# A change to a kernel

A Trainium2 kernel in Tile. Each change is traced through the code before it is run; then its result is given, and at the end why.

## The inputs

From the reference program:

~~~python
D_MODEL = 2048
BATCH = 1
SEQ = 256
DEPTH = 1
HEAD_DIM = 128
A_Q_HEADS = 8
A_KV_HEADS = 2
A_GROUP = A_Q_HEADS // A_KV_HEADS
A_HALF_WINDOW = 128
A_BLOCK = 128
B_PATTERNS = ((128, 1), (512, 4), (2048, 16))
B_N_GROUPS = len(B_PATTERNS)
B_HEADS_PER_GROUP = 4
B_HEADS = B_N_GROUPS * B_HEADS_PER_GROUP
B_BLOCK = 64
N_BUCKETS = 32
MAX_DISTANCE = 1024
N_BIAS_HEADS = A_Q_HEADS + B_HEADS
A_Q_W = A_Q_HEADS * HEAD_DIM
A_KV_W = A_KV_HEADS * HEAD_DIM
B_W = B_HEADS * HEAD_DIM
B_OUT_W = B_HEADS_PER_GROUP * HEAD_DIM
IN_PROJ_W = A_Q_W + 2 * A_KV_W + 3 * B_W + 2 * D_MODEL
D_FF = 11 * D_MODEL // 4
CONV_WIDTH = 3
PLE_DIM = 256
RMS_EPS = 1e-6
NEG_INF = -1e30
kernel_name = "hybrid_gated_window_dilated_encoder"
_drawn_inputs = setup_inputs
def setup_inputs(seed: int = 0) -> dict:
    key = jax.random.key(seed)
    ks = jax.random.split(key, 20)
    f32 = jnp.float32
    def nrm(k, shape, scale):
        return jax.random.normal(k, shape, f32) * scale
    def gain(k, shape):
        return 1.0 + 0.05 * jax.random.normal(k, shape, f32)
    return {
        "x": nrm(ks[0], (BATCH, SEQ, D_MODEL), 1.0),
        "p": nrm(ks[1], (DEPTH, BATCH, SEQ, PLE_DIM), 1.0),
        "rel_bias_table": nrm(ks[2], (N_BUCKETS, N_BIAS_HEADS), 0.5),
        "attn_norm": gain(ks[3], (DEPTH, D_MODEL)),
        "w_in": nrm(ks[4], (DEPTH, D_MODEL, IN_PROJ_W), D_MODEL ** -0.5),
        "sink_a": nrm(ks[5], (DEPTH, A_Q_HEADS), 0.5),
        "w_branch_a": nrm(ks[6], (DEPTH, A_Q_W, D_MODEL), A_Q_W ** -0.5),
        "w_branch_b": nrm(ks[7], (DEPTH, B_OUT_W, D_MODEL), B_OUT_W ** -0.5),
        "w_out": nrm(ks[8], (DEPTH, D_MODEL, D_MODEL), D_MODEL ** -0.5),
        "ffn_norm": gain(ks[9], (DEPTH, D_MODEL)),
        "w_ffn_gate": nrm(ks[10], (DEPTH, D_MODEL, D_FF), D_MODEL ** -0.5),
        "w_ffn_up": nrm(ks[11], (DEPTH, D_MODEL, D_FF), D_MODEL ** -0.5),
        "conv_w": nrm(ks[12], (DEPTH, CONV_WIDTH, D_FF), CONV_WIDTH ** -0.5),
        "conv_b": nrm(ks[13], (DEPTH, D_FF), 0.02),
        "w_ffn_down": nrm(ks[14], (DEPTH, D_FF, D_MODEL), D_FF ** -0.5),
        "ple_norm": gain(ks[15], (DEPTH, D_MODEL)),
        "w_ple_gate": nrm(ks[16], (DEPTH, D_MODEL, D_MODEL), D_MODEL ** -0.5),
        "w_ple_proj": nrm(ks[17], (DEPTH, PLE_DIM, D_MODEL), PLE_DIM ** -0.5),
        "final_norm": gain(ks[18], (D_MODEL,)),
    }
def setup_inputs(seed=0):
    import zlib
    import numpy as np
    out = dict(_drawn_inputs(seed))
    spreads = {}
    factors = {'attn_norm': 6.223, 'sink_a': 8.0, 'conv_b': 25.226, 'ple_norm': 54.928, 'ffn_norm': 6.725}
    for name, (base, spread) in spreads.items():
        noise = np.random.default_rng([zlib.crc32(name.encode()), seed]).standard_normal(out[name].shape)
        drawn = base * np.exp(spread * noise) if base else spread * noise
        out[name] = __import__('jax').numpy.asarray(drawn.astype(out[name].dtype))
    for name, factor in factors.items():
        out[name] = (out[name] * factor).astype(out[name].dtype)
    return out
~~~

## The kernel

This version passes the check below. Parts that the changes do not touch are left out, as marked.

~~~python
import math
from collections import deque
from contextlib import ExitStack
from functools import partial
import numpy as np
import concourse.bass as bass
import concourse.tile as tile
from concourse import mybir
from concourse._compat import with_exitstack
F32 = mybir.dt.float32
FR = mybir.dt.float32r
AF = mybir.ActivationFunctionType
ALU = mybir.AluOpType
AX = mybir.AxisListType
P = 128
T = 256
D = 2048
KC = D // P
HD = 128
QH, KVH = 8, 2
GRP = QH // KVH
HALF_A = 128
PATTERNS = ((128, 1), (512, 4), (2048, 16))
NG, HG = 3, 4
BH = NG * HG
NH = QH + BH
NBUCK = 32
MAXD = 1024
FF = 11 * D // 4
FC = FF // P
FHALF = FC // 2
EPS = 1e-6
NEG = -1e30
SCALE = HD ** -0.5
PIECE = 16
SUB = 8
AW = 3 * P
BW = T + 1
HALVES = [slice(t * P, (t + 1) * P) for t in range(2)]
TWINS = [slice(t, T, 2) for t in range(2)]
GELU_C = math.sqrt(2.0 / math.pi)
QA, KA, VA = 0, 8, 10
QB, KB, VB = 12, 24, 36
GA, GB = 48, 64
def _bucket(rel):
    half = NBUCK // 2
    exact = half // 2
    n = np.abs(rel)
    side = np.where(rel > 0, half, 0)
    nf = np.maximum(n, 1).astype(np.float64)
    large = exact + (np.log(nf / exact) / math.log(MAXD / exact) * (half - exact)).astype(np.int64)
    return side + np.where(n < exact, n, np.minimum(large, half - 1))
def _plan():
    def project(kind, i, n):
        jobs.append((kind, i, n))
# ... lines 56 to 74 left out
FIRST = 7
START = FIRST + 1
WARM = 8
JOINT = 4
LAG = 2
JOINED = 2
WIDE = 2 * T
_JOBS = _plan()
NA = len(_JOBS)
ALT = "ZsZZsZZs"
GATES = ("sssssYYs", "YsYYsYYs", "YsYYsYYs", "YsYYsYYs")
OUTS = ("ZZsZZsZs", "ZZsZZsZs")
DOWN = ("YYsYsYsYsYs", "ZsZZsZsZsZs")
ORDER = {stage: (0, 2, 1, 3, 5, 4, 6, 7) for stage in ("D0", "D1")}
def _ffn(half):
    jobs = []
    for f in range(FHALF + LAG):
        if f < FHALF:
            jobs.append(("g", half * FHALF + f))
        if f >= LAG:
            jobs.append(("u", half * FHALF + f - LAG))
    return jobs
def _pieces():
    pieces, stages = [], {}
    def blocks(stage, items):
        stages[stage] = range(len(pieces), len(pieces) + len(items) // PIECE)
        for i in range(0, len(items), PIECE):
            pieces.append(("f", items[i:i + PIECE]))
    def quads(stage, n0, n1, pattern, k0=0):
        stages[stage] = range(len(pieces), len(pieces) + len(pattern))
        for i, c in enumerate(pattern):
            pair = ORDER[stage][i] if stage in ORDER else i
            a, b = k0 + 2 * pair, k0 + 2 * pair + 1
            pieces.append((c, [(n1, a), (n1, b), (n0, a), (n0, b)] if c == "Z" else
                           [(n1, a), (n0, a), (n1, b), (n0, b)] if c == "Y" else
                           [(n0, a), (n1, a), (n1, b), (n0, b)]))
    def wide(stage, n, chunks):
        stages[stage] = range(len(pieces), len(pieces) + chunks // 4)
        for k in range(0, chunks, 4):
            pieces.append(("w", [(n, k + i) for i in range(4)]))
# ... lines 115 to 142 left out
_PIECES, _STAGES = _pieces()
_NPIECES = len(_PIECES)
# ... lines 145 to 158 left out
_UNITS, _UNITS_OF = _unit_list()
_FBLOCKS = [(u, o) for p, (kind, _) in enumerate(_PIECES) if kind == "f" for u in _UNITS_OF[p]
            for o in range(_UNITS[u][2] - _UNITS[u][1])]
_LAST_OF = {u: o for u, o in _FBLOCKS}
_EARLY = [0] + list(np.cumsum([_LAST_OF[u] + 1 for u in range(40)]))
STORE = {"w": 40, "v": 16}
RAW = 64
@with_exitstack
def _encoder(ctx: ExitStack, tc, xt, pt, xrow, cols, gainrow, table, onehot, mask, ident_in, wts, out):
    nc = tc.nc
    const = ctx.enter_context(tc.tile_pool(name="const", bufs=1))
    wpool = ctx.enter_context(tc.tile_pool(name="wpool", bufs=1))
    big = ctx.enter_context(tc.tile_pool(name="big", bufs=1))
    dram = ctx.enter_context(tc.tile_pool(name="dram", bufs=1, space=bass.MemoryType.DRAM))
    ps = ctx.enter_context(tc.tile_pool(name="ps", bufs=1, space=bass.MemoryType.PSUM))
    sc = ctx.enter_context(tc.tile_pool(name="sc", bufs=2))
    BANK = {"M2": 0, "M3": 1, "M4": 2, "M1": 3, "M7": 4, "M5": 5, "M6": 6, "P22": 7}
    RING = {"acc": (0, 1, 2), "sp": (3, 4), "pt": (5, 6), "misc": (7,), "e": (0, 1, 2, 3, 5, 6, 4)}
    turns = {"acc": 1}
    def bank(which, *shape):
        if which in RING:
            n = turns.get(which, 0)
            turns[which] = n + 1
            which = RING[which][n % len(RING[which])]
        else:
            which = BANK[which]
        return ps.tile(list(shape) or [P, 2 * T], F32, name="bank", tag="b%d" % which, bufs=1)
    def view(a, offset, *dims):
        return bass.AP(tensor=a.tensor, offset=a.offset + offset, ap=[a.ap[0], *([step, n] for step, n in dims)])
    flat = big.tile([P, KC + KC * T], F32, name="x", tag="R1")
    x = flat[:, KC:].rearrange("p (k t) -> p k t", t=T)
    cl = const.tile([P, 3 * KC + 4 * FC + QH], F32, name="cl")
    nc.scalar.dma_start(flat[:, :KC + T], xt[:, :KC + T])
    ident = const.tile([P, P], F32, name="ident")
    ones = const.tile([P, P], F32, name="ones")
    nc.vector.memset(ones, 1.0)
    mhalf = const.tile([P, 4], F32, name="mhalf")
    nc.vector.memset(mhalf, -0.5)
    warm = const.tile([P, 4], F32, name="warm")
# ... lines 198 to 201 left out
    def gain(i, n):
        n += (i - 1) * KC
        return cl[:, n:n + 1] if i else flat[:, KC + n:KC + n + 1]
    def tap(i, f):
        return cl[:, 3 * KC + i * FC + f:3 * KC + i * FC + f + 1]
# ... lines 207 to 210 left out
    rawt = wpool.tile([P, RAW * P], F32, name="raw")
# ... lines 212 to 214 left out
    def extend(which, pool):
        store[which] = [pool.tile([P, STORE[which] * P], FR, name=which + half) for half in ("h", "l")]
        (pending if taken else free).extend((which, b) for b in range(STORE[which]))
    extend("w", wpool)
    def runs_of(blocks):
        runs = []
        for o, b in enumerate(blocks):
            which, b = b if isinstance(b, tuple) else ("raw", b)
            if runs and runs[-1][0] == which and runs[-1][1] + runs[-1][3] == b:
                runs[-1][3] += 1
            else:
                runs.append([which, b, o, 1])
        return runs
    def load(p, a, b, src):
        mine = raws.setdefault(p, [])
        assert len(mine) == a
        mine += [rawfree.popleft() for _ in range(b - a)]
        for _, at_, o, n in runs_of(mine[a:b]):
            nc.sync.dma_start(rawt[:, at_ * P:(at_ + n) * P], src[:, o * P:(o + n) * P])
    def feed():
        while state["load"] < len(loads):
# ... lines 236 to 238 left out
            else:
# ... lines 240 to 242 left out
                kind = _PIECES[p][0]
                if kind in "ZY" and a in (0, 16):
                    assert adding[p] == 0
                    load(p, a, b, ahead[p][:, a // 16 * WIDE:][:, :WIDE])
                else:
                    load(p, a, b, wts[p][:, a * P:b * P])
            state["load"] += 1
    def sum_ahead(p):
        z = _PIECES[p][0] == "Z"
        ahead[p] = dram.tile([P, (1 + z) * WIDE], F32, name="ahead%d" % p)
        q = [wts[p][:, i * WIDE:(i + 1) * WIDE] for i in range(4)]
        three, two = ahead[p][:, :WIDE], ahead[p][:, z * WIDE:]
        steps = [(two, q[0], None), (two, q[1 + z], ALU.add)]
        if z:
            steps.append((three, two, ALU.bypass))
        steps.append((three, q[2 - z], ALU.add))
        adding[p] = len(steps)
        def step(dst, src, op):
            keep(nc.sync.dma_start(dst, src) if op is None else nc.gpsimd.dma_start(dst, src, accum_op=op))
            adding[p] -= 1
        return [partial(step, *e) for e in steps]
    def quarter(p, o, n=4):
        (_, at_, _, _), = runs_of(raws[p][o:o + n])
        return rawt[:, at_ * P:(at_ + n) * P]
    def sum_of_weights(p):
# ... lines 268 to 270 left out
        else:
            todo = [(4, ALU.subtract), (8, ALU.subtract), (12, ALU.add)]
            if len(runs_of(raws[p][4:12])) == 1:
                q = quarter(p, 4, 8)
                nc.vector.tensor_tensor(q, view(three, 0, (0, 2), (1, WIDE)), q, op=ALU.subtract)
                todo = todo[2:]
        for o, op in todo:
            q = quarter(p, o)
            nc.vector.tensor_tensor(q, three, q, op=op)
    def part_of(u, o, n):
        runs, gone = made[u]
        which, b, first, size = next(r for r in runs if r[2] <= o < r[2] + r[3])
        assert gone <= o and o + n <= first + size
        a = (b + o - first) * P
        return [t[:, a:a + n * P] for t in store[which]]
    def produce():
# ... lines 287 to 292 left out
        for o, e in zip(cuts, cuts[1:]):
# ... lines 294 to 296 left out
            nc.vector.tensor_tensor(lo, src, hi.bitcast(F32), op=ALU.subtract)
        if _PIECES[p][0] in "ZY" and a == 8 and u == _UNITS_OF[p][1]:
            sum_of_weights(p)
        start = left_of.get(p, 0)
        while start + 4 <= done:
            rawfree.extend(raws[p][start:start + 4])
# ... lines 303 to 306 left out
    def pump():
        while not state["early"] and state["unit"] < len(_UNITS):
            p, a, b, _ = _UNITS[state["unit"]]
            if len(free) < b - a:
                break
            produce()
    def weights(u, o, n=1):
        while state["unit"] <= u:
            produce()
        return part_of(u, o, n)
    def drop(u, n=None):
        n = n or len(taken[u])
        for _ in range(n):
            free.append(taken[u].popleft())
            if free[-1] == ("w", STORE["w"] - 1):
                free.extend(pending)
                pending.clear()
        made[u][1] += n
        if not taken[u]:
            del made[u], taken[u]
        pump()
    def block(acc, m, first, last):
        u, o = _FBLOCKS[state["at"]]
        hi, lo = weights(u, o)
        nc.tensor.matmul(acc, hi, m, start=first, stop=False, skip_group_check=True)
        nc.tensor.matmul(acc[:, T:], lo, m[:, :T], start=False, stop=last, skip_group_check=True)
        state["at"] += 1
        if o == _LAST_OF[u]:
            drop(u)
    def unit_blocks(i, todo):
# ... lines 337 to 356 left out
        for k in ks:
            run_due(i, k)
    def products(i, moving, n, accs):
        def todo():
            for k in range(n):
                for acc in accs:
                    yield acc, k, moving(k), k == 0, k == n - 1
        blocks, end = todo(), state["at"] + n * len(accs)
        while state["at"] < end:
            unit_blocks(i, blocks)
        assert next(blocks, None) is None
    def product(i, moving, n, ring):
        acc = bank(ring)
        products(i, moving, n, [acc])
        return acc
    def value_product(i, paired, n):
        accs = [bank("acc") for _ in range(2)]
        per = SUB // n
        for k0 in range(0, KC, per):
            u, o = _FBLOCKS[state["at"]]
            assert o == 0 and _LAST_OF[u] == SUB - 1
            for t, acc in enumerate(accs):
                tokens = (TWINS if paired else HALVES)[t]
                for k in range(k0, k0 + per):
# ... lines 381 to 388 left out
            drop(u)
        return accs
    def thirds(acc, stationary, w, first, last):
        (sh, sl), (wh, wl) = stationary, w
        nc.tensor.matmul(acc, sh, wh, start=first, stop=False)
        nc.tensor.matmul(acc, sh, wl, start=False, stop=False)
        nc.tensor.matmul(acc, sl, wh, start=False, stop=last)
    def part(m, t):
        return [m[:, c + t * P:c + (t + 1) * P] for c in (0, T)]
    def quad_stage(stage, moving, combos=None, tags=("M2", "M3", "M4", "P22")):
        pieces = list(_STAGES[stage])
        accs, left = {}, {}
        held["accs"] = accs
        def acc(name):
            if name not in accs:
                accs[name] = bank(name)
                return accs[name], True
            return accs[name], False
        for p in pieces:
            kind = _PIECES[p][0]
            for name in (list(tags) * 2 if kind == "s" else ["M1", "M7", "M5", "M6", "M2", "M3", "M4"]):
                left[name] = left.get(name, 0) + 1
        def put(name, stationary, w):
            a, first = acc(name)
            left[name] -= 1
            thirds(a, stationary, w, first, left[name] == 0)
        def cut(u, i):
            return weights(u, 4 * i, 4)
        for i, p in enumerate(pieces):
            kind = _PIECES[p][0]
            us = _UNITS_OF[p]
            pair = ORDER[stage][i] if stage in ORDER else i
            if (stage, pair) not in ends:
                a, b = moving(2 * pair), moving(2 * pair + 1)
            if kind == "s":
                final = i == len(pieces) - 1
                for g in range(8):
                    run_due(stage, i, g)
                    t, n, c = (g // 4, g // 2 % 2, g % 2) if final else (g // 2 % 2, g % 2, g // 4)
                    w = cut(us[c], n if c == 0 else 1 - n)
                    put(tags[2 * t + n], part((a, b)[c], t), w)
                    if not final and g % 4 == 3:
                        drop(us[c])
                if final:
                    drop(us[0])
                    drop(us[1])
            else:
                s = combos(pair)
                sums = [(s[:, 0, e], s[:, 1, e]) for e in range(4)]
                m1, m2, m4 = (part(a, 0), part(b, 0), part(b, 1)) if (stage, pair) not in ends else ends[stage, pair]
                if kind == "Z":
                    todo = (("M6", sums[1], 0, 0), ("M3", sums[3], 0, 1), ("M1", m1, 1, 0), ("M2", m2, 1, 1),
                            ("M7", sums[2], 2, 0), ("M4", m4, 2, 1), ("M5", sums[0], 2, 2))
                else:
                    todo = (("M6", sums[1], 0, 0), ("M1", m1, 0, 1), ("M3", sums[3], 1, 0), ("M2", m2, 1, 1),
                            ("M7", sums[2], 2, 0), ("M5", sums[0], 2, 1), ("M4", m4, 2, 2))
                for g, (name, stationary, u, c) in enumerate(todo):
                    run_due(stage, i, g)
                    put(name, stationary, cut(us[u], c))
                    drop(us[u], 4)
        return accs
    def wide_stage(stage, moving, names, joint=1):
        pieces = list(_STAGES[stage])
        accs = [bank(name) for name in names]
        alone = len(pieces) - joint
        for i, span in [(i, 1) for i in range(alone)] + [(alone, joint)]:
            g = 0
            for t in range(2):
                for c in range(4 * span):
                    run_due(stage, i, g)
                    g += 1
                    u = _UNITS_OF[pieces[i + c // 4]][c % 4 // 2]
                    w = weights(u, c % 2 * 4, 4)
                    k = 4 * i + c
                    thirds(accs[t], part(moving(k), t), w, k == 0, k == 4 * len(pieces) - 1)
                    if t and c % 2:
                        drop(u)
        return accs
    keep = tc.keep_in_program_order
    def gather(acc, scale=1.0, u=None, keep=lambda ins: ins):
        t = sc.tile([P, T], F32, name="t")
        keep(nc.scalar.activation(t, acc[:, T:], AF.Copy, scale=scale))
        if u is None:
            u = sc.tile([P, T], F32, name="u")
        if scale == 1.0:
            nc.vector.tensor_tensor(u, acc[:, :T], t, op=ALU.add)
        else:
            nc.vector.scalar_tensor_tensor(u, acc[:, :T], scale, t, op0=ALU.mult, op1=ALU.add)
        return u
    def halves(dst, src):
        nc.scalar.activation(dst[:, :T], src, AF.Copy)
        nc.vector.tensor_tensor(dst[:, T:], src, dst[:, :T].bitcast(F32), op=ALU.subtract)
    def gained(dst, src, g):
        nc.scalar.activation(dst[:, :T], src, AF.Copy, scale=g)
        nc.vector.scalar_tensor_tensor(dst[:, T:], src, g, dst[:, :T].bitcast(F32),
                                       op0=ALU.mult, op1=ALU.subtract)
    def sums(total, columns):
        s = bank("misc", P, len(columns))
        for c, tokens in enumerate(columns):
            keep(nc.tensor.matmul(s[:, c:c + 1], total[:, tokens], ones[:, :1], start=True, stop=True))
        return s
    def root(s, n):
        v = sc.tile([P, n], F32, name="rv")
        nc.vector.tensor_scalar(v, s, 1.0 / D, EPS, op0=ALU.mult, op1=ALU.add)
        r = sc.tile([P, n], F32, name="rr", bufs=4)
        nc.gpsimd.tensor_tensor(r, v, mhalf[:, :n], op=ALU.pow)
        return r
    def diagonal(r):
        dg = sc.tile([P, T], F32, name="rdg", bufs=1)
        for t in range(2):
            nc.vector.tensor_scalar(dg[:, t * P:(t + 1) * P], ident, r[:, t:t + 1], None, op0=ALU.mult)
        return dg
    def spread(key, dg):
        b = bank("misc", P, T)
        nc.tensor.matmul(b, ones, dg, start=True, stop=True)
        rt[key] = sc.tile([P, T], F32, name="rms", bufs=1)
        nc.scalar.activation(rt[key], b, AF.Copy)
    def rms(i, total, key, columns=HALVES):
        def ask():
            rc[key] = root(sums(total, columns), len(columns))
            dg = diagonal(rc[key])
            at(i[1], spread, key, dg)
        at(i[0], ask)
    def spread_sums(pieces, slots):
        last = len(slots) - 10
        for e, p in enumerate(pieces):
            first = e * last // max(len(pieces) - 1, 1)
            for n, step in enumerate(sum_ahead(p)):
                at(slots[first + 3 * n], step)
    due, rt, rc, held = {}, {}, {}, {}
    def at(i, f, *a):
        due.setdefault(i, []).append((f, a))
    def run_due(*i):
        for f, a in due.pop(i, []):
            f(*a)
        if i[0] == "B0" and i[1] < 4:
            for k in range(2):
                run_due(NA + i[1], 2 * i[2] + k)
    att = ExitStack()
    ap_ = att.enter_context(tc.tile_pool(name="att", bufs=2))
    ya = big.tile([P, QH, 2 * T], FR, name="ya")
    yb = {}
    hs = big.tile([P, KC, 2 * T], FR, name="hs", tag="R0")
    tot = ap_.tile([P, T], F32, name="tot", bufs=1)
    oh = ap_.tile([NBUCK, 2 * T], F32, name="oh", tag="near", bufs=1)
    mk = ap_.tile([NH, 2 * T], F32, name="mk", tag="s1", bufs=2)
    tb = ap_.tile([NBUCK, NH], F32, name="tb", tag="k", bufs=7)
# ... lines 536 to 542 left out
    def load_tokens(a, b):
        nc.sync.dma_start(flat[:, KC + a * T:KC + b * T], xt[:, KC + a * T:KC + b * T])
    for step in order:
        if len(step) == 3:
            loads.append(step)
        elif step[0]:
            loads.append(partial(load_tokens, *step))
    for dst, src in ((cl, cols), (ident, ident_in), (oh, onehot), (tb, table), (mk, mask)):
        loads.append(partial(nc.sync.dma_start, dst, src))
    for p in range(FIRST, _NPIECES):
        kind = _PIECES[p][0]
        loads += {"Z": [(p, 0, 4), (p, 4, 16), (p, 16, 20)], "Y": [(p, 0, 4), (p, 4, PIECE)]}.get(kind, [(p, 0, 8), (p, 8, PIECE)])
    feed()
    squares = ap_.tile([P, 4, T], F32, name="squares", tag="s3", bufs=1)
    def square(c):
        q = ap_.tile([P, 4, T], F32, name="sq4", tag="v%d" % (2 + c % 2 * 2), bufs=1) if c else squares
        nc.scalar.activation(q, x[:, 4 * c:4 * c + 4, :], AF.Square)
        if c:
            nc.vector.tensor_tensor(squares, squares, q, op=ALU.add)
    firsts = [bank(tag) for tag in ("acc", "acc", "acc", "sp", "sp", "pt", "pt")]
    turns["acc"] = 1
    ready = done = 0
# ... lines 565 to 577 left out
    def first_gather(i):
        firsts[i] = gather(firsts[i], SCALE if _JOBS[i][0] == "q" else 1.0,
                           ap_.tile([P, T], F32, name="first", tag="k", bufs=7), keep)
# ... lines 581 to 587 left out
    pump()
    b = bank("misc", NH, 2 * T)
    nc.tensor.matmul(b, tb, oh, start=True, stop=True)
    rows = ap_.tile([NH, 2 * T], F32, name="rows", tag="s1", bufs=2)
    keep(nc.vector.tensor_tensor(rows, b, mk, op=ALU.add))
    hold = dram.tile([NH, 2 * T], F32, name="hold")
    nc.sync.dma_start(hold, rows)
    hb = big.tile([P, QH * AW + BH * BW], F32, name="hb", tag="R1")
    hba = hb[:, :QH * AW].rearrange("p (h c) -> p h c", c=AW)
    hbb = hb[:, QH * AW:QH * AW + BH * BW].rearrange("p (h c) -> p h c", c=BW)
    def bias(h0, n):
        if h0 < QH:
            dst, lines = hba[:, h0:h0 + n, :], [[1, P]]
        else:
            dst, lines = hbb[:, h0 - QH:h0 - QH + n, :], [[2, P]]
        nc.sync.dma_start(dst, bass.AP(tensor=hold.tensor, offset=hold.offset + h0 * 2 * T,
                                       ap=lines + [[2 * T, n], [1, dst.shape[-1]]]))
    def paired(a, back=False):
        return view(a, T - 1, (-1, P), (-P, 2)) if back else view(a, 0, (1, P), (P, 2))
    def pairs(a):
        return view(a, 0, (2, P), (1, 2))
    qs, ks, vs = {}, {}, {}
    def thrice(out, stationary, moving, first=True, last=True):
        (sh, sl), (mh, ml) = stationary, moving
        nc.tensor.matmul(out, sh, ml, start=first, stop=False, skip_group_check=True)
        nc.tensor.matmul(out, sl, mh, start=False, stop=False, skip_group_check=True)
        nc.tensor.matmul(out, sh, mh, start=False, stop=last, skip_group_check=True)
    def scores(heads, y):
        n = len(heads)
        wide = T if n == 1 else 2 * T
        s = ap_.tile([P, 2, wide], F32, name="s", tag="s%d" % n, bufs=2 if n == 1 else 1)
        h, k = heads[0]
        sp = bank("sp", P, 2, T)
        for t in range(2):
            thrice(sp[:, t, :], [qs[h][:, c + t * P:c + (t + 1) * P] for c in (0, T)], [ks[k][:, :T], ks[k][:, T:]])
        a, step = (hba[:, h, :], P) if n == 1 else (hbb[:, h - QH, :], 1)
        nc.vector.tensor_tensor(s[:, :, :T], sp, view(a, 0, (step, 2), (1, T)), op=ALU.add)
        if n > 1:
            sp = bank("sp", P, 2, T)
            for g, (h, k) in enumerate(heads[1:]):
                for t in range(2):
# ... lines 629 to 633 left out
        mx = ap_.tile([P, 2], F32, name="mx")
        nc.vector.tensor_reduce(mx, s, axis=AX.X, op=ALU.max)
        nm = ap_.tile([P, 2], F32, name="nm")
        if n == 1:
            sk = sinks[:, y:y + 1]
            nc.vector.tensor_scalar(nm, mx, sk, -1.0, op0=ALU.max, op1=ALU.mult)
        else:
            nc.vector.tensor_scalar(nm, mx, -1.0, None, op0=ALU.mult)
        den = ap_.tile([P, 2], F32, name="den")
        for t in range(2):
            nc.scalar.activation(s[:, t, :], s[:, t, :], AF.Exp, bias=nm[:, t:t + 1], accum_out=den[:, t:t + 1])
        if n == 1:
            es = ap_.tile([P, 2], F32, name="es")
            nc.scalar.activation(es, nm, AF.Exp, bias=sk)
            nc.vector.tensor_tensor(den, den, es, op=ALU.add)
        rd = ap_.tile([P, 32], F32, name="rd")
        nc.vector.reciprocal(rd[:, :2], den)
        for t in range(2):
            nc.vector.tensor_scalar(s[:, t, :], s[:, t, :], rd[:, t:t + 1], None, op0=ALU.mult)
        return s
    def turn(s):
        n = s.shape[-1] // P
        near = ap_.tile([P, 2, 2, T], FR, name="near", bufs=1)
        far = ap_.tile([P, 2, T], F32, name="far", bufs=1) if n > 2 else None
        for c in range(0, n, 2):
            p = bank("pt", P, 2, T)
            for k in range(2):
                for t in range(2):
# ... lines 662 to 668 left out
    def values(w, heads, y):
        near, far = w
        o = bank(held.get("out", "misc"), P, T)
        for t in range(2):
            thrice(o, vs[heads[0][1]][t], [near[:, c, t, :] for c in range(2)], t == 0, t == 1 and len(heads) == 1)
        for g, (_, k) in enumerate(heads[1:]):
            for t in range(2):
                nc.tensor.matmul(o[:, t * P:(t + 1) * P], vs[k][1 - t], far[:, g, t * P:(t + 1) * P],
                                 start=False, stop=(g == len(heads) - 2), skip_group_check=True)
        if y >= QH:
            yb[y - QH] = big.tile([P, 2 * T], FR, name="yb", tag="yb%d" % (y - QH))
# ... lines 680 to 687 left out
    def attend(i, heads, y):
        def first():
            s = scores(heads, y)
            def second():
                w = turn(s)
                at((i + 3, 4), values, w, heads, y)
            at((i + 2, 11 if len(heads) == 1 else 12), second)
        at((i + 1, 9), first)
    def after(job, i, acc, u=None):
        kind, n = job[0], job[1]
        if kind == "v":
# ... lines 699 to 702 left out
            if near:
                v = ap_.tile([P, 2, 2, w], FR, name="v", tag="v%d" % len(n), bufs=1)
            else:
                j = (n[0] - KVH) % HG
                v = [big.tile([P, 2, T], F32, name="vf", tag="yb%d" % (j + i)) for i in range(2)]
# ... lines 708 to 724 left out
        if near:
            r = ap_.tile([P, 2 * T], FR, name=kind + "f", bufs=4 if kind == "q" else 2)
# ... lines 727 to 738 left out
        else:
            r = ap_.tile([P, T], F32, name=kind, bufs=4 if kind == "q" else 7)
# ... lines 741 to 750 left out
    def summed(*stages):
        return [p for stage in stages for p in _STAGES[stage] if _PIECES[p][0] in "ZY"]
# ... lines 753 to 779 left out
    def open_tok():
        att.close()
        held["tok"] = ctx.enter_context(tc.tile_pool(name="tok", bufs=1))
        extend("v", held["tok"])
    def outputs():
        held["c"] = [held["tok"].tile([P, 2 * WIDE], F32, name="c", tag="c%d" % (t + 1)) for t in range(2)]
        return held["c"]
    def row_sums(stage, last, finish):
        names = ("M2", "M3", "M4", "P22")
        def first():
            c = outputs()
            a = held["accs"]
            nc.scalar.activation(c[0][:, cut[0]], a["M1"], AF.Copy)
            nc.vector.tensor_tensor(c[0][:, cut[1]], c[0][:, cut[0]], a["M6"], op=ALU.subtract)
            nc.vector.tensor_tensor(c[1][:, cut[0]], a["M7"], c[0][:, cut[1]], op=ALU.add)
            nc.vector.tensor_tensor(c[0][:, cut[1]], a["M5"], c[0][:, cut[1]], op=ALU.subtract)
            nc.vector.tensor_tensor(c[1][:, cut[1]], a["M5"], c[1][:, cut[0]], op=ALU.subtract)
        def end(t, n):
            finish(t, n, held["accs"][names[2 * t + n]])
        at((stage, last, 0), first)
        for t in range(2):
            for n in range(2):
                at((stage, last, 2 * (2 * t + n + 1)), end, t, n)
    def quads(stage, moving, combos, finish):
        last = len(_STAGES[stage]) - 1
        row_sums(stage, last, finish)
        quad_stage(stage, moving, combos)
        run_due(stage, last, 8)
    def sums_of(u, tag, s=None):
        tok = held["tok"]
        f = tok.tile([P, 4, P], F32, name="cmb")
# ... lines 811 to 815 left out
        if s is None:
            s = tok.tile([P, 2, 4, P], FR, name="S", tag="S%d" % tag if tag < 5 else "act2")
# ... lines 818 to 821 left out
    def combine(key, m, pair, tag):
        u = held["tok"].tile([P, 2, T], F32, name="pair", bufs=2)
        both = m[:, 2 * pair:2 * pair + 2].bitcast(F32)
        nc.vector.tensor_tensor(u, both[:, :, :T], both[:, :, T:], op=ALU.add)
        combos[key, pair] = sums_of(u, tag)
    def turn_back(which, pair, dst, src, scale):
        p = bank(which, P, 2, T)
        for k in range(2):
# ... lines 830 to 839 left out
    def merged_pair(which, pair, c):
        turn_back(which, pair, held["merged"], lambda t: c[t][:, pair % 2 * T:(pair % 2 + 1) * T], None)
    def merged_turns(stage, j, c):
        for i, when in enumerate(((stage, 0, 6), (stage, 1, 4)) if stage == "D0" else ((stage, 0, 3), (stage, 1, 1))):
            at(when, merged_pair, "P22", 2 * j + i, c)
    def halved(r):
        h = sc.tile([P, 2], F32, name="rh", bufs=1)
        nc.vector.tensor_scalar(h, r[:, :2], 0.5, None, op0=ALU.mult)
        return h
    at(("B0", 3, 0), open_tok)
# ... lines 850 to 852 left out
    def load_rows(n):
        if n == 0:
            held["rows"] = big.tile([P, 2, D], F32, name="xr", tag="ya")
        keep(nc.sync.dma_start(held["rows"][:, :, cut[n]], xrow[:, :, cut[n]]))
    for n in range(2):
        at(("bb3", 0, 4 * n), load_rows, n)
    for j in range(4):
        def gated(t, n, a):
            c = held["c"][t][:, cut[n]]
            nc.vector.tensor_tensor(c, a, c, op=ALU.add)
            a = c
            nc.scalar.activation(c, a, AF.Tanh, scale=rh[:, t:t + 1])
        if j == 1:
            at(("ba1", 0, 0), combine, "merged", held["merged"], 0, 4)
        if j == 3:
            at(("B3", 2, 4), combine, "merged", held["merged"], 2, 0)
            at(("B3", 4, 4), combine, "merged", held["merged"], 3, 1)
            at(("B3", 7, 4), combine, "merged", held["merged"], 5, 5)
        quads("B%d" % j, lambda k: hs[:, k, :], lambda i: combos["hs", i], gated)
        if j == 0:
            held["merged"] = big.tile([P, KC, 2 * T], FR, name="merged", tag="R1")
        c = held["c"]
        for half, (stage, y, names) in enumerate((("ba%d" % j, lambda k: ya[:, k, :], ("M1", "M6")), ("bb%d" % j, yb.get, ("M7", "M5")))):
            accs = wide_stage(stage, y, names)
            for t in range(2):
                m = c[t][:, cut[half]]
                nc.vector.scalar_tensor_tensor(m, m, 1.0, accs[t], op0=ALU.add, op1=ALU.mult)
                if half:
                    nc.vector.tensor_tensor(c[t][:, cut[0]], c[t][:, cut[0]], m, op=ALU.add)
        merged_turns("B%d" % (j + 1) if j < 3 else "D0", j, c)
    xr = held["rows"]
    def residual(stage, s, moving, key, square):
        wide = slice(2 * s * WIDE, 2 * (s + 1) * WIDE)
        def finish(t, n, a):
            r = xr[:, t, cut[2 * s + n]]
            nc.vector.tensor_tensor(r, r, a, op=ALU.add)
            if n:
                nc.vector.tensor_tensor(xr[:, t, wide], xr[:, t, wide], held["c"][t], op=ALU.add)
            if n and square:
                nc.scalar.activation(held["c"][t], xr[:, t, wide], AF.Square,
                                     accum_out=held["ssq"][:, s, t:t + 1])
        quads(stage, moving, lambda i: combos[key, i], finish)
    def rows_pair(which, pair, dst, scale):
        turn_back(which, pair, dst, lambda t: xr[:, t, pair * T:(pair + 1) * T], scale)
    def rows_root():
        q = sc.tile([P, 2], F32, name="rs", bufs=1)
        nc.vector.tensor_tensor(q, held["ssq"][:, 0], held["ssq"][:, 1], op=ALU.add)
        return root(q, 2)
    for n in range(2):
        at(("D0", n, 0), load_rows, 2 + n)
    at(("D0", 2, 4), combine, "merged", held["merged"], 6, 2)
    held["ssq"] = sc.tile([P, 2, 2], F32, name="ssq", bufs=1)
    residual("D0", 0, lambda k: held["merged"][:, k, :], "merged", True)
    hf = big.tile([P, KC, 2 * T], FR, name="hf", tag="R0")
    for pair, when in enumerate((("D1", 0, 6), ("D1", 1, 3))):
        at(when, rows_pair, "P22", pair, hf, 1)
    residual("D1", 1, lambda k: held["merged"][:, k, :], "merged", True)
    for pair, (k, which) in enumerate(((0, "M2"), (1, "M3"), (2, "M4"), (4, "P22"), (5, "M2"), (8, "M3"))):
        at(("E0", k), rows_pair, which, 2 + pair, hf, 1)
    def norm_columns():
        at(("E0", 13), spread, 1, diagonal(rows_root()))
    at(("E0", 8), norm_columns)
    def activation_row(k):
        place = held["act"][k % FHALF // 2]
        return place[k % 2] if isinstance(place, list) else place[:, k % 2, :]
    def places(half):
# ... lines 919 to 921 left out
        act = big.tile([P, 2 * D * 2], FR, name="act", tag="R1")
        at_ = 0
        for i in seven[2:]:
            d = act[:, at_:at_ + 14 * P].rearrange("p (c b t) -> p c b t", c=2, t=P)
            found[i] = lambda d=d: (d[:, :, :3], d[:, :, 3:])
            at_ += 14 * P
        for i in eight[:-4]:
            d = act[:, at_:at_ + 4 * T].rearrange("p (k t) -> p k t", k=2)
            found[i] = lambda d=d: d
            at_ += 4 * T
        assert at_ <= 4 * D
        for j, i in enumerate(seven[:2]):
            found[i] = lambda j=j: (tok.tile([P, 2, 3, P], FR, name="ends", tag="S%d" % (2 + j)),
                                    tok.tile([P, 2, 4, P], FR, name="S", tag="S%d" % j))
        for j, i in enumerate(eight[-4:]):
            if j < 2:
                found[i] = lambda j=j: [big.tile([P, 2 * T], FR, name="act1", tag="yb%d" % (2 * j + k)) for k in range(2)]
            else:
                found[i] = lambda j=j: tok.tile([P, 2, 2 * T], FR, name="act1", tag=("S4", "act2")[j - 2])
        return found
    def both(a):
        return view(a, 0, (0, 2), (1, T))
    def mlp(kind, n, acc):
        tok, k = held["tok"], n % 2
        if kind == "g":
            if k == 0:
                held["gate"] = tok.tile([P, 2, 2, T], F32, name="gw", tag="c%d" % (n // 2 % 2 + 1))
            g, c = (held["gate"][:, i] for i in range(2))
            gather(acc, u=g[:, k])
            if k == 0:
                return
            nc.vector.tensor_tensor(g, g, both(rt[1]), op=ALU.mult)
            for i in range(2):
                f = n - 1 + i
                nc.scalar.activation(c[:, i], g[:, i], AF.Identity, scale=tap(1, f), bias=tap(3, f))
                nc.vector.scalar_tensor_tensor(c[:, i, 1:], g[:, i, :-1], tap(0, f), c[:, i, 1:],
                                               op0=ALU.mult, op1=ALU.add)
                nc.vector.scalar_tensor_tensor(c[:, i, :-1], g[:, i, 1:], tap(2, f), c[:, i, :-1],
                                               op0=ALU.mult, op1=ALU.add)
            nc.scalar.activation(g, c, AF.Square, scale=math.sqrt(0.044715))
            nc.vector.scalar_tensor_tensor(g, g, 1.0, c, op0=ALU.add, op1=ALU.mult)
            nc.scalar.activation(g, g, AF.Tanh, scale=GELU_C)
            nc.vector.scalar_tensor_tensor(c, g, 1.0, c, op0=ALU.add, op1=ALU.mult)
            held["gelu", n] = c
        else:
            if k == 0:
                held["pair"] = tok.tile([P, 2, T], F32, name="pair", bufs=2)
            u = held["pair"]
            gather(acc, u=u[:, k])
            if k == 0:
                return
            nc.vector.scalar_tensor_tensor(u, u, 0.5, both(rt[1]), op0=ALU.mult, op1=ALU.mult)
            nc.vector.tensor_tensor(u, u, held.pop(("gelu", n)), op=ALU.mult)
            pair = n % FHALF // 2
            place = held["act"][pair] = held["places"][pair]()
# ... lines 977 to 985 left out
            for b, k, t0, t1 in ((0, 0, 0, P), (1, 1, 0, T)):
# ... lines 987 to 989 left out
                nc.vector.tensor_tensor(o[:, 1], v, o[:, 0].bitcast(F32), op=ALU.subtract)
            combos["act", pair] = sums_of(u, None, y)
            for j in range(2):
                ends["F%d%d" % (half, j), pair] = [(x[:, 0, b], x[:, 1, b]) for b in range(3)]
    ph_, pl_ = [], []
    def load_last():
        held["pr"] = held["tok"].tile([P, 2, T], F32, name="pair", bufs=2)
        keep(nc.sync.dma_start(held["pr"], pt))
    def split_last():
        for k in range(2):
            ph_.append(sc.tile([P, T], FR, name="t"))
            pl_.append(sc.tile([P, T], FR, name="u"))
            nc.scalar.activation(ph_[k], held["pr"][:, k], AF.Copy)
            nc.vector.tensor_tensor(pl_[k], held["pr"][:, k], ph_[k].bitcast(F32), op=ALU.subtract)
    for half in range(2):
# ... lines 1005 to 1007 left out
        stage = "E%d" % half
        accs = [bank(which) for which in ("M1", "M6", "M7", "M5")[:joint]]
        if joint:
            products(stage, lambda k: hf[:, k, :], KC, accs)
        for (kind, n), a in zip(jobs, accs):
            mlp(kind, n, a)
        turns["e"] = 5 if half else 2
        spread_sums(summed("F10", "F11") + summed("G0")[3:] if half else summed("F00", "F01") + summed("G0")[:3],
                    [(stage, i, 0) for i in range(1, len(jobs) - joint)])
        for i, (kind, n) in enumerate(jobs[joint:]):
            run_due(stage, i, 0)
            mlp(kind, n, product(stage, lambda k: hf[:, k, :], KC, "e"))
        if half:
            at(("F10", 2, 0), load_last)
            at(("F10", 9, 0), split_last)
            held["ssq"] = sc.tile([P, 2, 2], F32, name="ssq", bufs=1)
        residual("F%d0" % half, 0, activation_row, "act", half)
        if half:
            pl = big.tile([P, KC, 2 * T], FR, name="pl", tag="R0")
            for pair, when in enumerate((("F11", 0, 6), ("F11", 1, 2), ("F11", 1, 5), ("F11", 2, 1))):
                at(when, rows_pair, "P22", pair, pl, 2)
            at(("F11", 2, 4), combine, "pl", pl, 0, 0)
            at(("F11", 4, 4), combine, "pl", pl, 2, 1)
        residual("F%d1" % half, 1, activation_row, "act", half)
    last = big.tile([P, 6 * 2 * WIDE], F32, name="last", tag="R1")
    ph = last[:, :2 * D].rearrange("p (t c) -> p t c", t=2)
    gains = last[:, 2 * D:]
    at(("G2", 0, 0), lambda: keep(nc.sync.dma_start(gains, gainrow)))
    for pair, which in enumerate(("M2", "M3", "M4", "P22")):
        at(("pp0", 0, 4 + pair), rows_pair, which, 4 + pair, pl, 2)
    def ple_root():
        held["rp"] = halved(rows_root())
    at(("pp1", 0, 0), ple_root)
    at(("pp1", 0, 4), combine, "pl", pl, 3, 2)
    at(("G2", 0, 2), combine, "pl", pl, 5, 3)
    at(("G2", 1, 2), combine, "pl", pl, 6, 4)
    names = ("M1", "M6", "M7", "M5")
    class Rows:
        def __init__(self, k):
            self.k = k
        def __getitem__(self, i):
            c = i[1]
            h = (ph_, pl_)[c.start >= T][self.k]
            return h[:, c.start % T:c.start % T + P]
    for s in range(2):
        def project(t, n, a):
            nc.scalar.activation(ph[:, t, cut[2 * s + n]], a, AF.Copy, scale=0.5)
        for e in range(4):
            at(("pp%d" % s, 0, 2 * e + 2), lambda e: project(e // 2, e % 2, held["accs"][names[e]]), e)
        quad_stage("pp%d" % s, Rows, tags=names)
        run_due("pp%d" % s, 0, 8)
    ssq = sc.tile([P, 2, 5], F32, name="ssq3", bufs=1)
    def ple(t, n, a, c):
        r = xr[:, t, cut[n]]
        nc.scalar.activation(c, a, AF.Tanh, scale=held["rp"][:, t:t + 1])
        nc.vector.scalar_tensor_tensor(c, c, 1.0, ph[:, t, cut[n]], op0=ALU.add, op1=ALU.mult)
        nc.vector.tensor_tensor(r, r, c, op=ALU.add)
        nc.scalar.activation(c, r, AF.Square, accum_out=ssq[:, t, n:n + 1])
        nc.vector.tensor_tensor(r, r, gains[:, cut[n]], op=ALU.mult)
    def first_rows(t, n, a):
        c = held["c"][t][:, cut[n]]
        nc.vector.tensor_tensor(c, a, c, op=ALU.add)
        ple(t, n, c, c)
    c = outputs()
    for a, t in zip(wide_stage("G2", lambda k: pl[:, k, :], ("M2", "M4")), range(2)):
        ple(t, 2, a, c[t][:, cut[0]])
    quads("G0", lambda k: pl[:, k, :], lambda i: combos["pl", i], first_rows)
    c = outputs()
    accs = wide_stage("G3", lambda k: pl[:, k, :], ("M5", "M6"), 2)
    known = sc.tile([P, 2], F32, name="known", bufs=1)
    nc.vector.tensor_reduce(known, ssq[:, :, :3], axis=AX.X, op=ALU.add)
    nc.vector.tensor_scalar(known, known, D * EPS, None, op0=ALU.add)
    for t in range(2):
        for h in range(2):
            cols = slice(3 * WIDE + h * T, 3 * WIDE + (h + 1) * T)
            u, r = c[t][:, WIDE + h * T:WIDE + (h + 1) * T], xr[:, t, cols]
            nc.scalar.activation(u, accs[t][:, h * T:(h + 1) * T], AF.Tanh, scale=held["rp"][:, t:t + 1])
            nc.vector.scalar_tensor_tensor(u, u, 1.0, ph[:, t, cols], op0=ALU.add, op1=ALU.mult)
            nc.vector.tensor_tensor(r, r, u, op=ALU.add)
            nc.scalar.activation(u, r, AF.Square, accum_out=ssq[:, t, 3 + h:4 + h])
        v = sc.tile([P, 1], F32, name="v3")
        nc.vector.tensor_tensor(known[:, t:t + 1], known[:, t:t + 1], ssq[:, t, 3:4], op=ALU.add)
        nc.vector.tensor_scalar(v, ssq[:, t, 4:], known[:, t:t + 1], 1.0 / D, op0=ALU.add, op1=ALU.mult)
        r = sc.tile([P, 1], F32, name="r3")
        nc.gpsimd.tensor_tensor(r, v, mhalf[:, :1], op=ALU.pow)
        nc.vector.tensor_tensor(xr[:, t, cut[3]], xr[:, t, cut[3]], gains[:, cut[3]], op=ALU.mult)
        for n in range(4):
            row = xr[:, t, cut[n]]
            if n == 1:
                nc.scalar.activation(row, row, AF.Copy, scale=r)
            else:
                nc.vector.tensor_scalar(row, row, r, None, op0=ALU.mult)
            (nc.scalar if n % 2 else nc.sync).dma_start(out[:, t, cut[n]], row)
    assert not due and not made and state["unit"] == len(_UNITS), (due, made)
def _layout(inputs):
    f = np.float32
    w = {n: np.asarray(inputs[n])[0] for n in ("w_in", "w_branch_a", "w_branch_b", "w_out", "w_ffn_gate",
                                                "w_ffn_up", "w_ffn_down", "w_ple_gate", "w_ple_proj")}
    wts = np.empty((_NPIECES, P, PIECE * P), f)
    for i, (kind, items) in enumerate(_PIECES):
        if kind == "f":
            cols = [w[name][k * P:(k + 1) * P, n * P:(n + 1) * P] for name, k, n in items]
        else:
            cols = [w[name][k * P:(k + 1) * P, n:n + WIDE] for (name, n), k in items]
        wts[i] = np.concatenate(cols, axis=1)
    feats = lambda a: np.asarray(a).reshape(-1, P).T
    xt = np.asarray(inputs["x"])[0].T.reshape(KC, P, T).transpose(1, 0, 2)
    xt = np.concatenate([feats(inputs["attn_norm"][0]), xt.reshape(P, KC * T)], axis=1)
    xrow = np.asarray(inputs["x"])[0].reshape(2, P, D).transpose(1, 0, 2)
    pt = np.asarray(inputs["p"])[0, 0].T.reshape(2, P, T).transpose(1, 0, 2)
    cw = np.asarray(inputs["conv_w"])[0]
    cols = np.concatenate(
        [feats(inputs["ffn_norm"][0]), feats(inputs["ple_norm"][0]),
         feats(inputs["final_norm"]), feats(cw[0]), feats(cw[1]), feats(cw[2]), feats(inputs["conv_b"][0]),
         np.broadcast_to(np.asarray(inputs["sink_a"])[0], (P, QH))], axis=1)
    gainrow = np.broadcast_to(np.asarray(inputs["final_norm"]), (P, D))
    rel = np.arange(2 * T) - (T - 1)
    onehot = (np.arange(NBUCK)[:, None] == _bucket(rel)[None, :]).astype(f)
    mask = np.zeros((NH, 2 * T), f)
    mask[:QH] = np.where(np.abs(rel) <= HALF_A, 0.0, NEG)
    for g, (window, dil) in enumerate(PATTERNS):
        ok = (rel % dil == 0) & (np.abs(rel) <= window // (2 * dil) * dil)
        mask[QH + g * HG:QH + (g + 1) * HG] = np.where(ok, 0.0, NEG)
    return {
        "xt": xt, "pt": pt, "xrow": xrow, "cols": cols, "gainrow": gainrow,
        "table": np.asarray(inputs["rel_bias_table"]), "onehot": onehot,
        "mask": mask, "ident": np.eye(P, dtype=f), "wts": wts,
    }
def kernel(**inputs):
    import concourse.bacc as bacc
    from concourse.bass_utils import run_bass_kernel_spmd as run
    nc = bacc.Bacc("TRN2", target_bir_lowering=False, num_devices=1, dynamic_dma_scratch_size=1024)
    arrays, args = {}, []
    for name, a in _layout(inputs).items():
        a = np.ascontiguousarray(a)
        arrays[f"in_{name}"] = a
        args.append(nc.dram_tensor(f"in_{name}", a.shape, mybir.dt.from_np(a.dtype), kind="ExternalInput").ap())
    args.append(nc.dram_tensor("out_0", (P, 2, D), F32, kind="ExternalOutput").ap())
# ... lines 1146 to 1148 left out
    o = np.asarray(r.results[0]["out_0"])
    return np.ascontiguousarray(o.transpose(1, 0, 2).reshape(T, D))[None]
~~~

## The check

Each version is built for the chip and then run in the instruction-level simulator with its race detector on. The run must end, and the outputs must be finite and agree with the reference within bounds. A version can fail by a data race, a semaphore race, a deadlock, NaN or inf, wrong values, a read of memory that it has not written, or a refusal by the build. The simulator fills memory that was never written with NaN and refuses most reads of bytes that still belong to an earlier tile. Tile gives a tile its slot at its first write; tiles of one tag take their slots in the order in which the code first writes them, while other ready work may be reordered; a deadlock over slots is found when the kernel is built. The race detector takes semaphore waits and drains, with what follows from them, as order. Queue order serves between TensorE's matmuls and transposes, except in the row-tile case below; on another engine it does not order a compute instruction's write after an earlier compute instruction's read, whatever the distance. It also counts as data races, when nothing orders them, two engines on one PSUM bank and 32-partition quadrant, reads included; two matmuls from different row tiles of one tiling mode into one bank and quadrant; and two Pool instructions in which different Q7 cores both read or both write the same 16 partitions, the cores being counted from each operand's start partition. A wait on an engine's compute instruction covers its earlier compute instructions. Most reads of SBUF or PSUM bytes last written under another tensor's name are refused, padding included.

## Change 1, to the kernel above

~~~diff
--- before.py
+++ after.py
@@ -1076,7 +1076,7 @@
     accs = wide_stage("G3", lambda k: pl[:, k, :], ("M5", "M6"), 2)
     known = sc.tile([P, 2], F32, name="known", bufs=1)
     nc.vector.tensor_reduce(known, ssq[:, :, :3], axis=AX.X, op=ALU.add)
-    nc.vector.tensor_scalar(known, known, D * EPS, None, op0=ALU.add)
+    nc.vector.tensor_scalar(known, known, 1.0 / D, EPS, op0=ALU.mult, op1=ALU.add)
     for t in range(2):
         for h in range(2):
             cols = slice(3 * WIDE + h * T, 3 * WIDE + (h + 1) * T)
@@ -1084,12 +1084,12 @@
             nc.scalar.activation(u, accs[t][:, h * T:(h + 1) * T], AF.Tanh, scale=held["rp"][:, t:t + 1])
             nc.vector.scalar_tensor_tensor(u, u, 1.0, ph[:, t, cols], op0=ALU.add, op1=ALU.mult)
             nc.vector.tensor_tensor(r, r, u, op=ALU.add)
-            nc.scalar.activation(u, r, AF.Square, accum_out=ssq[:, t, 3 + h:4 + h])
-        v = sc.tile([P, 1], F32, name="v3")
-        nc.vector.tensor_tensor(known[:, t:t + 1], known[:, t:t + 1], ssq[:, t, 3:4], op=ALU.add)
-        nc.vector.tensor_scalar(v, ssq[:, t, 4:], known[:, t:t + 1], 1.0 / D, op0=ALU.add, op1=ALU.mult)
+            if h == 0:
+                nc.scalar.activation(u, r, AF.Square, scale=D ** -0.5, accum_out=ssq[:, t, 3:4])
+            else:
+                nc.vector.tensor_tensor_reduce(u, r, r, 1.0 / D, known[:, t:t + 1], ALU.mult, ALU.add, ssq[:, t, 4:])
         r = sc.tile([P, 1], F32, name="r3")
-        nc.gpsimd.tensor_tensor(r, v, mhalf[:, :1], op=ALU.pow)
+        nc.gpsimd.scalar_tensor_tensor(r, ssq[:, t, 4:], ssq[:, t, 3:4], mhalf[:, :1], op0=ALU.add, op1=ALU.pow)
         nc.vector.tensor_tensor(xr[:, t, cut[3]], xr[:, t, cut[3]], gains[:, cut[3]], op=ALU.mult)
         for n in range(4):
             row = xr[:, t, cut[n]]
~~~

### Trace

1. The hunks in order.
 - Hunk 1, line a: `known` [P,2] becomes `known * (1.0 / D) + EPS` in place of `known + D * EPS`, on VectorE.
 - Hunk 2, h = 0: the ACT Square gains `scale=D ** -0.5`, accumulating into `ssq[:, t, 3:4]`.
 - Hunk 2, h = 1: the ACT Square gives way to `nc.vector.tensor_tensor_reduce(u, r, r, 1.0 / D, known[:, t:t + 1], ALU.mult, ALU.add, ssq[:, t, 4:])`.
 - Removed: tile `v` (tag v3) and two VectorE ops, one of which updated `known`.
 - Pool: `tensor_tensor(r, v, mhalf)` becomes `scalar_tensor_tensor(r, ssq[:, t, 4:], ssq[:, t, 3:4], mhalf[:, :1], add, pow)`. No PSUM bank or semaphore is named.

2. Who writes `ssq` before `known` reads columns 0 to 2? The tile is [P, 2, 5]. `ple(t, 2, ...)` after G2 writes column 2 for t = 0 and 1. G0's `first_rows` calls `ple(t, n, c, c)` with n = 0, 1. `run_due(stage, last, 8)` in `quads` emits the last of these before G3. All six columns are written under the name `ssq3`, so the `tensor_reduce` reads only written bytes.

3. Does the arithmetic still give the mean square plus EPS? Before: (S0+S1+S2 + D·EPS + S3 + S4)/D. After: `known` = (S0+S1+S2)/2048 + 1e-6. Column 3 holds the sum of (r·2048^-0.5)², which is S3/2048, because ACTIVATE computes func(scale·in + bias). With seed `known` and a product scaled by 1/2048, column 4 holds known + S4/2048. Pool adds column 3. The total is the same, over 512+512+512+256+256 = 2048 columns. The power -0.5 follows from `mhalf`, set to -0.5.

4. Could the scale also multiply the seed? The call passes the scale and the scalar as separate operands. A scaled seed would lose most of the variance. The printed lines do not define the builder's meaning, and the Trainium skill does not say; scaling the op0 product and seeding the op1 reduction is the reading that fits the operand order. This remains a modest residual doubt.

5. t = 0, h = 0: cols 1536:1792, `u` = c[0][:, 512:768]. Tanh reads bank M5 columns 0:256, VectorE finishes `r`, ACT squares into `u` and column 3. h = 1: cols 1792:2048, `u` = c[0][:, 768:1024]; VectorE writes `r`, then reads it twice and overwrites `u`. The previous value of `u` was consumed by the add just before, on VectorE. Does the same-engine read of `r` go unordered? VectorE's pipeline flush is not a visibility fence, as the Trainium skill's VectorE page warns; Tile records RAW and WAR on these tiles and emits the waits. t = 1 repeats with c[1], bank M6 and `ssq[:, 1, 3:]`.

6. Operand legality of the reduce: `u`, `r`, `r` are [P, 256] F32 in SBUF, all starting at partition 0, so no quadrant mismatch arises. The seed is a [P,1] F32 pointer and the accumulator is [P,1] F32. `u` and `r` are separate tiles, `c` and `xr`, so port order on overlapping operands does not enter. No low-precision accumulation occurs.

7. Pool instruction: all operands are SBUF F32 [P,1], all on partitions 0 to 127, so each core stays in its own 16 partitions; PSUM is not touched. The exponent `mhalf[:, :1]` is a tensor input and column 3 the pointer scalar. `pow` already runs on Pool through `root`. Whether Pool takes the scalar_tensor_tensor form is not stated in the Trainium skill; add and pow as elementwise ALU ops leave no visible refusal.

8. Do Pool's reads race with t = 1's writes into `ssq`? Pool reads bytes of columns 3 and 4 at t = 0; t = 1 writes at element offsets 8 and 9, disjoint from 3 and 4. Pool's read waits for two producers, ACT for column 3 and VectorE for column 4; both are tracked accesses of one tile. `known` has no later write after hunk 1, so its seed reads face no WAR.

9. The multiply of `xr[:, t, cut[3]]` by `gains` overwrites `r` after ACT's Square of h = 0 and the reduce of h = 1 read it. The ACT read is a cross-engine WAR, tracked by Tile. Slots: v3 vanishes, r3 keeps two buffers for two tiles, so space only shrinks and no slot cycle is added.

10. Weighing: sums, writers and orders close. The riskiest new access is the seeded reduce into `ssq[:, t, 4:]`, read by Pool; it closes through `known` being complete before the loop and Tile's dependency on `ssq`. Remaining risk is a builder refusal of one of the two new instruction forms, then the seed's meaning. A pass is forecast.

Verdict before the run: it passes the check (chance of passing: 70 in 100).

### Result

The version was refused by the build.

~~~text
ValueError: I-12007: Engine Pool is invalid for TensorScalarPtr instruction. Must be DVE. A scalar_tensor_tensor runs only on the Vector engine (DVE), and the compiler refuses the program. Use nc.vector.scalar_tensor_tensor
  line 1147, in kernel: _encoder(tc, *args)
  line 1092, in _encoder: nc.gpsimd.scalar_tensor_tensor(r, ssq[:, t, 4:], ssq[:, t, 3:4], mhalf[:, :1], op0=ALU.add, op1=ALU.pow)
~~~

## Trying a fix

The message says that a `scalar_tensor_tensor` becomes a TensorScalarPtr instruction, which engine Pool may not run; only the Vector engine may. Line 1092 is the call that change 1 wrote on `nc.gpsimd`, to add `ssq[:, t, 3:4]` to `ssq[:, t, 4:]` and raise the sum to `mhalf` in one instruction. Before it, Pool ran `tensor_tensor` with `ALU.pow`, as `root` still does. All other printed `scalar_tensor_tensor` calls are on `nc.vector`. A repair that keeps the power on Pool has to deliver one finished column to a Pool `tensor_tensor`. Column 3 is complete after h = 0, so adding it to `known[:, t:t + 1]` there makes it part of the seed of the h = 1 reduce. This keeps the seeded reduce and the single Pool instruction, with no addition after the reduce.

~~~diff
--- before.py
+++ after.py
@@ -1087,8 +1087,9 @@
             if h == 0:
                 nc.scalar.activation(u, r, AF.Square, scale=D ** -0.5, accum_out=ssq[:, t, 3:4])
+                nc.vector.tensor_tensor(known[:, t:t + 1], known[:, t:t + 1], ssq[:, t, 3:4], op=ALU.add)
             else:
                 nc.vector.tensor_tensor_reduce(u, r, r, 1.0 / D, known[:, t:t + 1], ALU.mult, ALU.add, ssq[:, t, 4:])
         r = sc.tile([P, 1], F32, name="r3")
-        nc.gpsimd.scalar_tensor_tensor(r, ssq[:, t, 4:], ssq[:, t, 3:4], mhalf[:, :1], op0=ALU.add, op1=ALU.pow)
+        nc.gpsimd.tensor_tensor(r, ssq[:, t, 4:], mhalf[:, :1], op=ALU.pow)
         nc.vector.tensor_tensor(xr[:, t, cut[3]], xr[:, t, cut[3]], gains[:, cut[3]], op=ALU.mult)
         for n in range(4):
~~~

Pool returns to the instruction form that `root` uses. `known` gains S3/2048 before it seeds the reduce, so column 4 ends as the full mean square plus EPS, provided the builder scales only the product. Tile orders the new addition after ACT's column 3 and before the reduce. No tile or slot is added. The refusal came after the first `tensor_tensor_reduce` had been traced, so its call form was accepted; its later lowering and the meaning of its seed remain the main risks. Chance of passing: 80 in 100.

The patched version passed the check.

The pass confirms that the Pool `tensor_tensor` is accepted and that the seeded reduce gives values within bounds; the patched version was not run on a chip. The patch cures the fault for the check. It gives up the addition fused into the power: one of the two VectorE operations that change 1 removed returns, and the h = 1 reduce now waits for ACT's column 3. A Pool `tensor_tensor` addition before the power is another place, not tried.

## Why change 1 failed

The deciding rule comes from the build: engine and instruction form are checked together while the kernel is traced, and a `scalar_tensor_tensor`, which becomes a TensorScalarPtr instruction, is refused on Pool; the message names the engine and the form as the fault, and no ALU operation, shape or dtype. Before the change, `nc.gpsimd.tensor_tensor(r, v, mhalf[:, :1], op=ALU.pow)` kept Pool on a form with two tensors, because VectorE had already put the sum into `v`.

On a chip. The build refuses this version, so no program exists and nothing reaches a chip.

The trace in hindsight. Step 7 reached the right line and went wrong. It found no statement that Pool takes the form and then closed with "add and pow as elementwise ALU ops leave no visible refusal". Legality of the ALU operations was taken for legality of the instruction form on that engine, and the absence of a rule closed the step.

The printed code gave a warning sign: `gather`, `gained`, `mlp` and `ple` all issue the form from `nc.vector`, while the Pool arithmetic shown is only `nc.gpsimd.tensor_tensor`, with `mhalf` as a full tensor operand. That pattern does not prove the refusal, yet it marked the call as a new pairing of engine and form that needed evidence.

Step 10 named the seeded reduce as the riskiest access and left the refusal as a residue. The patched version keeps that reduce, with the scale 1.0 / D and `known[:, t:t + 1]` as seed, and its values agree with the reference, which bears out step 4's reading of the operands.

To carry over. When a change fuses an operation into `scalar_tensor_tensor`, check that the engine named takes that instruction form, apart from whether it supports the ALU operations; this builder accepts it from `nc.vector` only and refuses it from `nc.gpsimd`.
